# A change to a kernel

A Trainium2 kernel in raw Bass. Each change is traced through the code before it is run; then its result is given, and at the end why.

## The inputs

From the reference program:

~~~python
D_MODEL = 1024
BATCH = 1
SEQ = 512
DEPTH = 1
N_MIXERS = 2
N_META = 16
FOX_HEADS = 16
FOX_HEAD_DIM = D_MODEL // FOX_HEADS
FOX_Q_BLOCK = 128
HGRN_EXPAND = 128
HGRN_HEADS = D_MODEL // HGRN_EXPAND
HGRN_DK = HGRN_EXPAND
HGRN_DV = D_MODEL // HGRN_HEADS
HGRN_CHUNK = 64
FFN_HIDDEN = -(-8 * D_MODEL // (3 * 256)) * 256
N_FOX = (DEPTH + N_MIXERS - 1) // N_MIXERS
N_HGRN = DEPTH // N_MIXERS
EPS = 1e-6
GLA_HEADS = 4
GLA_DK = D_MODEL // 2 // GLA_HEADS
GLA_DV = D_MODEL // GLA_HEADS
GLA_GATE_RANK = 16
GLA_GATE_TAU = 16.0
GLA_CHUNK = 64
GLA_IN = 2 * GLA_HEADS * GLA_DK + GLA_HEADS * GLA_DV + GLA_GATE_RANK + GLA_HEADS * GLA_DV
MLA_HEADS = 8
MLA_NOPE = 128
MLA_ROPE = 64
MLA_V = D_MODEL // MLA_HEADS
MLA_Q_LORA = D_MODEL // 4
MLA_KV_LORA = D_MODEL // 8
MLA_IN = MLA_Q_LORA + MLA_KV_LORA + MLA_ROPE
MLA_SCALE = (MLA_NOPE + MLA_ROPE) ** -0.5
ROPE_THETA = 10000.0
Q_BLOCK = 128
MOE_GROUPS = 8
MOE_PER_GROUP = 8
MOE_EXPERTS = MOE_GROUPS * MOE_PER_GROUP
def setup_inputs(seed=0):
    out = dict(first_inputs(seed))
    for name, value in second_inputs(seed + 1).items():
        if name != "x":
            out[name + "_2"] = value
    return out
def setup_inputs(seed=0):
    import zlib
    import numpy as np
    out = dict(_drawn_inputs(seed))
    spreads = {}
    factors = {'attn_norm': 3.454, 'fox_q_norm': 5.936, 'fox_k_norm': 4.235, 'ffn_norm': 4.125}
    for name, (base, spread) in spreads.items():
        noise = np.random.default_rng([zlib.crc32(name.encode()), seed]).standard_normal(out[name].shape)
        drawn = base * np.exp(spread * noise) if base else spread * noise
        out[name] = __import__('jax').numpy.asarray(drawn.astype(out[name].dtype))
    for name, factor in factors.items():
        out[name] = (out[name] * factor).astype(out[name].dtype)
    return out
~~~

## The kernel

This version passes the check below. Parts that the changes do not touch are left out, as marked.

~~~python
from contextlib import ExitStack
import concourse.bass as bass
from concourse import mybir
F32 = mybir.dt.float32
F32R = mybir.dt.float32r
I32 = mybir.dt.int32
U32 = mybir.dt.uint32
ALU = mybir.AluOpType
ACT = mybir.ActivationFunctionType
AX = mybir.AxisListType.X
P = 128
EPS = 1e-6
# ... lines 13 to 33 left out
def program(nc, x, meta_tokens, attn_norm, ffn_norm, final_norm, fox_w_in, fox_b_f, fox_q_norm, fox_k_norm,
            fox_w_out, ffn_w_in, ffn_w_out, attn_norm_2, ffn_norm_2, final_norm_2, gla_w_in, gla_w_gate,
            gla_b_gate, gla_out_norm, gla_w_o, moe_w_group, moe_w_expert, moe_w1, moe_w3, moe_w2, out):
    _, SEQ, D = x.shape
    META = meta_tokens.shape[0]
    T = SEQ // P
    KD = D // P
    HEADS = fox_b_f.shape[1]
    HD = D // HEADS
# ... lines 43 to 62 left out
    assert (META, HD, GK, GV, KF) == (16, 64, 128, 256, 2) and KD == 8 and T == 4
    c_dram = nc.dram_tensor("c_dram", [HEADS, L], F32)
    with ExitStack() as ctx:
# ... lines 66 to 70 left out
        def bank(b, n=1):
            return ps[:, b * 512:(b + n) * 512]
# ... lines 73 to 80 left out
        mkv = sb("mkv", 2 * D)
        arena, arenar = with_halves("arena", 6144, 0, 6144)
# ... lines 83 to 118 left out
        qkvg = big[:, :].rearrange("p (t n) -> p t n", t=T)
# ... lines 120 to 132 left out
        CB = L + SEQ - P
# ... lines 134 to 138 left out
        PT = [[wring[:, tail + 2 * CB + (2 * i + e) * SEQ:tail + 2 * CB + (2 * i + e + 1) * SEQ] for e in range(2)] for i in range(2)]
        PTm = [[arena[0:META, 3712 + 2 * CB + (2 * i + e) * P:3712 + 2 * CB + (2 * i + e + 1) * P] for e in range(2)] for i in range(2)]
# ... lines 141 to 160 left out
        kst = mkv[:, :].rearrange("p (h t d) -> p h t d", h=GH, t=T)
# ... lines 162 to 215 left out
        s_T = sem("probs_transposed")
        s_ptA = sem("probsT_out_act")
# ... lines 218 to 303 left out
        def add_tile(name, cols, parts, release=None, ends=None, hold=None):
# ... lines 305 to 309 left out
            if release is None:
                chunk_at[name] = len(chunks)
                for c in range(k if cols == 512 else 1):
                    chunks.append((name, c) if cols == 512 else (name, None))
                    if ends is None or c < k - 1 and cols == 512:
                        n_ck[0] += 1
                        released.append((s_ck, n_ck[0]))
                    else:
                        released.append(ends)
                release = hold or (s_lo, len(chunks))
            tile_names.append(name)
            tiles.append((slot, [(view[:, a:a + n, c:c + s.shape[2]], s) for a, n, c, s in parts], release))
# ... lines 322 to 324 left out
        for name, j in (("k", 0), ("f", 0), ("k", 1), ("q", 0), ("q", 1), ("g", 0), ("g", 1), ("v", 0), ("v", 1)):
            c0 = {"q": 0, "k": D, "v": 2 * D, "g": 3 * D, "f": 4 * D}[name] + j * 512
            if name == "f":
                unitsB += [("f", 0, 0, "D"), ("ft", 0, 0, "D")]
                chunk_at["f0"] = len(chunks)
                chunks.append(("f0", None))
                released.append((s_mB, len(unitsB) - 1))
                tile_at["f0"], tile_ready["f0"] = fweights, (s_wf, 16)
            else:
                if (name, j) in META_EARLY:
                    unitsB.append((name, j, T, "A"))
                unitsB += [(name, j, t, "A" if name == "g" else "AD"[t % 2]) for t in range(T)]
                ends = (s_mB, len(unitsB))
                if (name, j) == ("k", 0):
                    unitsB.append((name, j, T, "A"))
# ... lines 340 to 343 left out
            if (name, j) == ("k", 1):
                unitsB.append(("c", 0, 0, "D"))
            elif (name, j) == ("q", 0):
                unitsB += [("ct", 0, 0, "D"), ("cm", 0, 0, "D")]
        first_of = {v[:2]: u for u, v in reversed(list(enumerate(unitsB)))}
        unit_of = {v[:3]: u for u, v in enumerate(unitsB)}
# ... lines 350 to 357 left out
        for f0, f1 in halves:
# ... lines 359 to 361 left out
            for j in range(2):
                n_out += 4
                out_tiles[f0, j] = []
                for a in range(f0, f1, 8):
# ... lines 366 to 368 left out
                    out_tiles[f0, j].append((f"out{j}_{a}", a, n))
# ... lines 370 to 372 left out
        for name, c0, n in (("a", 2 * QK + D, 1), ("q", 0, 1), ("k", QK, 1), ("v", 2 * QK, 2), ("r", 2 * QK + D + RANK, 2)):
            for j in range(n):
                if name == "a":
                    unitsG.append((name, 0, 0, "D"))
                elif name != "r":
                    for t in range(T):
                        unitsG.append((name, j, t, {"q": "A", "k": "D", "v": "D"}[name]))
# ... lines 380 to 392 left out
        rtw = mkv[:, 0:KD * NR].rearrange("p (k n) -> p k n", k=KD)
# ... lines 394 to 470 left out
        OB, QB = 6, 7
# ... lines 472 to 479 left out
        def probsT_out(s, e):
            return s_ptA, 2 * s + e + 1
        block = ctx.enter_context(nc.Block())
        at13 = [big[:, 0:4096], big[:, 6144:10240], wring[:, 0:4096], wring[:, 4096:8192], big[:, 12288:16384], hT_t[:, :]]
        at2 = [big[:, 4096:6144], big[:, 10240:12288], wring[:, tail:tail + 2048], wring[:, tail + 2048:tail + 4096], mkv[:, :]]
# ... lines 485 to 554 left out
        def _(sp):
# ... lines 556 to 563 left out
            for w, (slot, dmas, release) in enumerate(tiles):
# ... lines 565 to 594 left out
            def gate_up_in(e, j, last=None):
# ... lines 596 to 598 left out
                for g, src in enumerate((W1, W3)):
# ... lines 600 to 644 left out
        def _(act):
# ... lines 646 to 652 left out
            for i, v in enumerate((fox_q_norm, fox_k_norm)):
                for e in range(2):
                    act.dma_start(gain_rows[rows + i:rows + i + 1, e * HD:(e + 1) * HD], v).then_inc(s_gin, 16)
# ... lines 656 to 687 left out
            def proj_out(tile):
                for u, (name, j, t, eng) in enumerate(unitsB):
                    if eng == "A" and (name, j) == tile:
# ... lines 691 to 695 left out
                        if t == T:
                            for g in range(4):
                                last = act.copy(mkv[0:META, o - D + g * P:o - D + (g + 1) * P], bank(u % 8)[32 * g:32 * g + META, 0:P])
                            last.then_inc(s_eA, 1)
                        else:
                            act.copy(qkvg[:, t, o:o + 512], bank(u % 8)).then_inc(s_eA, 1)
            g_at = chunk_at["g0"]
            def before_chunk(c):
# ... lines 704 to 715 left out
                if 0 <= n < 2 * T:
                    headsq(n, qkvg[:, n % T, n // T * D:(n // T + 1) * D])
                elif n == 2 * T:
                    headsq(n, mkv[0:META, 0:D], META)
# ... lines 720 to 749 left out
            def pt_out(s):
                i = s % T
                for e in range(2):
# ... lines 753 to 755 left out
                    if i < T - 1:
                        act.copy(PTm[s % 2][e], ptmbank(i, e))
# ... lines 758 to 760 left out
                    act.copy(PT[s % 2][e][:, 0:P * (i + 1)], ptbank(e)[:, 0:P * (i + 1)]).then_inc(s_ptA, 1)
# ... lines 762 to 807 left out
            def gla_proj_out(kind):
                for u, (name, j, t, eng) in enumerate(unitsG):
# ... lines 810 to 831 left out
            def before_gla(c):
# ... lines 833 to 840 left out
                for h, (j, k) in enumerate(HEAD_AT):
# ... lines 842 to 993 left out
        def _(pe):
# ... lines 995 to 1028 left out
            def project(units, first, name, j, n, hTl, moving, sA, sD, done):
                mine = [u for u, v in enumerate(units) if v[:2] == (name, j) and v[2] < T]
# ... lines 1031 to 1059 left out
            def meta_rows(name, j):
                u = unit_of[name, j, T]
                free(unitsB, u, s_eA, s_eD)
                for k in range(KD):
                    for g in range(4):
                        last = pe.matmul(bank(u % 8)[32 * g:32 * g + META, 0:P], hTm[:, k, :], tile_at[f"{name}{j}"][:, k, g * P:(g + 1) * P],
                                         start=(k == 0), stop=(k == KD - 1), skip_group_check=True)
# ... lines 1067 to 1077 left out
            def in_groups(o, w, hTl):
                for a in range(0, KD, 4):
                    for n, half in enumerate((hTl, hTh)):
                        for g in range(4):
                            last = pe.matmul(o[g * C:(g + 1) * C, :], w[:, a + g, :], half[a + g].bitcast(F32), start=(a == 0 and n == 0),
                                             stop=(a == 4 and n == 1), skip_group_check=True)
                return last
            def forget_by_token():
                u = first_of["ft", 0]
                pe.wait_ge(s_eD, evacs(unitsB, u - 1))
                pe.wait_ge(s_sel, 1)
                for t in range(T):
                    last = pe.matmul(bank(u % 8)[:, t * HEADS:(t + 1) * HEADS], fT[:, t * P:(t + 1) * P], sel[:, :], start=True, stop=True)
                last.then_inc(s_mB, 1)
            def cumulated():
                pe.wait_ge(s_lf, 4)
                u = first_of["c", 0]
                free(unitsB, u, s_eA, s_eD)
                b = bank(u % 8)
                H = HEADS
                for t in range(T):
                    o = b[:, t * H:(t + 1) * H]
                    pe.matmul(o, ones[0:META, :], zf[0:META, T * H:(T + 1) * H], start=True, stop=False)
                    for j in range(t):
                        pe.matmul(o, ones[:, :], zf[:, j * H:(j + 1) * H], start=False, stop=False)
                    pe.matmul(o, tri[:, :], zf[:, t * H:(t + 1) * H], start=False, stop=True)
                pe.matmul(b[0:META, T * H:(T + 1) * H], tri[0:META, 0:META], zf[0:META, T * H:(T + 1) * H],
                          start=True, stop=True).then_inc(s_mB, 1)
            def decay_rows():
                u = first_of["ct", 0]
                pe.wait_ge(s_c, 1)
                free(unitsB, u, s_eA, s_eD)
                for t in range(T):
                    last = pe.transpose(bank(u % 8)[0:HEADS, t * P:(t + 1) * P], ncc[:, t * HEADS:(t + 1) * HEADS], ident[:, :])
                last.then_inc(s_mB, 1)
                free(unitsB, u + 1, s_eA, s_eD)
                pe.transpose(bank((u + 1) % 8)[0:HEADS, 0:META], ncc[0:META, T * HEADS:(T + 1) * HEADS],
                             ident[0:META, 0:META]).then_inc(s_mB, 1)
            def meta_keys():
                pe.wait_ge(s_kam, 1)
                pe.wait_ge(s_eA, evacs(unitsB, unit_of["v", 0, T - 2]))
                pe.wait_ge(s_eD, evacs(unitsB, unit_of["v", 0, T - 1]))
                for p in range(PAIRS):
                    last = pe.transpose(bank(3)[:, p * META:(p + 1) * META], mkv[0:META, p * P:(p + 1) * P], ident[0:META, 0:META])
                last.then_inc(s_qkt, 1)
            def qk(p, i):
                pe.wait_ge(s_stage, 2 * p + i + 1)
                if p and i:
                    pe.wait_ge(s_qkA, 2 * p + 2)
                elif p > 1:
                    pe.wait_ge(*probsT_out((p - 1) * T - 1, 1))
                b = bank(QB if p else 1 + i)
                for t in range(T):
                    last = pe.transpose(b[:, t * P:(t + 1) * P], (qa, ka)[i][:, t, :], ident[:, :])
                last.then_inc(s_qkt, 1)
            def scores(s):
                p, i = divmod(s, T)
                n = META + P * (i + 1)
                if i == 0:
                    pe.wait_ge(s_qkA, 2 * p + 3)
                if s >= 2:
                    pe.wait_ge(s_mx, 2 * (s - 1))
                if i == 0 and p:
                    pe.wait_ge(s_sp, p)
                mid = [0, n - P * ((i + 1) // 2), min(n, 512)] if i else [0, n]
                todo = [(s, a, b) for a, b in zip(mid, mid[1:])] + ([(s + 1, 512, L)] if i == T - 2 else [])
                for r, a, b in todo:
                    for e in range(2):
                        d = slice(e * HD, (e + 1) * HD)
                        last = pe.matmul(sbank(r, e, a, b), QT[p % 2][d, r % T * P:(r % T + 1) * P], KT[p % 2][d, a:b], start=True, stop=True)
                last.then_inc(s_S, 1)
            def ptrans(s):
                i = s % T
                for e in range(2):
                    pe.wait_ge(s_pn, 2 * s + e + 1)
                    if s:
                        pe.wait_ge(*probsT_out(s - 1, e))
                    if i == T - 1:
                        pe.wait_ge(s_qkA, min(2 * p + 5, 2 * PAIRS + 1))
                    v = Pb[s % 3][e]
                    pe.transpose(ptmbank(i, e), v[:, 0:META], ident[:, :])
                    for j in range(i + 1):
                        last = pe.transpose(ptbank(e)[:, P * j:P * (j + 1)], v[:, META + P * j:META + P * (j + 1)], ident[:, :])
# ... lines 1161 to 1180 stand in the diff
                    cumulated()
                elif name == "ct":
                    decay_rows()
                elif name == "f":
                    forget_by_head()
                else:
                    project(unitsB, (name, j) == ("k", 0), name, j, 0, hTl_first, name != "g", s_eA, s_eD, s_mB)
                    if (name, j) == ("k", 0):
                        meta_rows(name, j)
            def banks_free(units, sA, sD):
                pe.wait_ge(sA, sum(v[3] == "A" for v in units))
                pe.wait_ge(sD, sum(v[3] == "D" for v in units))
            pe.wait_ge(s_qkA, 3)
            scores(0)
            banks_free(unitsB, s_eA, s_eD)
            scores(1)
            for s in range(NS):
                p, i = divmod(s, T)
                if s + 2 < NS:
                    scores(s + 2)
                if s:
                    pv(s - 1)
                if i == 0 and p + 1 < PAIRS:
                    qk(p + 1, 0)
                ptrans(s)
                if i == 0 and p + 1 < PAIRS:
                    qk(p + 1, 1)
            pv(NS - 1)
            def output_sums(group, items, banks_ready, done=None, together=False):
                n = len(items)
                body = items[:n - CK_SLOTS] if together else items
                for i, (name, k, x, ready) in enumerate(body):
                    w = chunk(name, k)
                    if i == 0:
                        banks_ready()
                    for t in range(T):
                        if t == 0 or i == 0:
                            ready(t)
                        last = three(bank(4 * group + t), cut(x, t * P, (t + 1) * P), w, i == 0, i == n - 1)
                        if i == n - 1:
                            last.then_inc(s_mO, 1)
                    if i < n - 1:
                        last.then_inc(s_ck, 1)
                if together:
                    rest, ws = items[len(body):], []
                    for t in range(T):
                        for i, (name, k, _, ready) in enumerate(rest):
                            if t == 0:
                                ws.append(chunk(name, k))
                                ready(t)
                            w = ws[i]
                            last = three(bank(4 * group + t), cut(items[len(body) + i][2], t * P, (t + 1) * P), w,
                                         False, i == CK_SLOTS - 1)
                        last.then_inc(s_mO, 1)
            def attn_banks(j):
                if j == 0:
                    pe.wait_ge(s_mx, 2 * NS)
                else:
                    pe.wait_ge(*probsT_out(NS - 1, 1))
                    pe.wait_ge(s_prod, PAIRS)
            for j in range(2):
                output_sums(j, [(f"wo{j}", k, (hTh[k], hTl_first[k]), lambda t, k=k: pe.wait_ge(s_olo, k + 1)) for k in range(KD)],
                            lambda: attn_banks(j), together=j == 1)
            def rows_turned(t):
                pe.wait_ge(s_go, GH * (t + 1))
                if t == 0:
                    pe.wait_ge(s_S2, 6 * GH)
                elif t in (1, 3):
                    pe.wait_ge(s_rtD, 2 * (t - 1) if t == 1 else 4)
                for i in range(2):
                    for q in range(4):
                        k = 4 * i + q
                        last = pe.transpose(bank(ROW_BANKS[t][i])[:, q * P:(q + 1) * P], xn[:, t, k * P:(k + 1) * P], ident[:, :])
                    last.then_inc(s_rt, 1)
            def out_three(j, t, k, w):
                return three(bank(SUM_BANKS[j][t]), cut((hTh[k], hTl_later[k]), t * P, (t + 1) * P), w, k == 0, k == KD - 1)
            def out_projection(ahead_of_last):
                ws = []
                rows_turned(1)
                pe.wait_ge(s_S2, 7 * GH)
                for t in range(T):
                    for k in range(CK_SLOTS):
                        if t == 0:
                            ws.append(chunk("gwo0", k))
# ... lines 1265 to 1287 left out
                for t in range(T):
                    if t == T - 1:
                        ahead_of_last()
                    for k in range(KD - CK_SLOTS, KD):
                        if t == 0:
                            ws.append(chunk("gwo1", k))
# ... lines 1294 to 1325 left out
            for u, (name, j, t, eng) in enumerate(unitsG):
# ... lines 1327 to 1347 left out
            for j in range(2):
                for k in range(KD):
                    w = chunk(f"gr{j}", k)
                    for t in range(T):
                        if k == 0 and j == 0:
                            pe.wait_ge(s_gD, evacs(unitsG, max(u for u, v in enumerate(unitsG) if v[:3] == ("v", 0, t))))
# ... lines 1354 to 1371 left out
            def in_tile(t):
                for h in range(GH):
                    if t >= 2:
                        pe.wait_ge(s_go, (t - 2) * GH + (h | 1) + 1)
                    last = pe.matmul(obank(h, t), atm[:, h, t, :], gv[:, t, h * GV:(h + 1) * GV], start=(h % 2 == 0), stop=False,
                                     skip_group_check=True)
                    if t == 0:
                        last.then_inc(s_in, 1)
            def from_states(cs):
                for h in range(GH):
                    for c in cs:
                        rows = slice(c % 2 * CH, (c % 2 + 1) * CH)
                        pe.wait_ge(s_S2, (c - 1) * GH + h + 1)
                        pe.matmul(obank(h, c // 2)[rows, :], qiT[:, h, c * CH:(c + 1) * CH], St[:, h, c % 2, :],
                                  start=False, stop=(c % 2 == 1), skip_group_check=True).then_inc(s_in, 1)
# ... lines 1387 to 1422 left out
            def added_up(p, parts):
                for i, (m, v, at) in enumerate(parts):
                    n = v.shape[1]
                    last = pe.matmul(bank(LOGIT_BANKS[p])[:, at * EXPERTS:(at + n) * EXPERTS].rearrange("p (t n) -> p t n", t=n), m[:, :], v,
                                     start=(i == 0 and at == 0), stop=(i == len(parts) - 1), skip_group_check=True)
# ... lines 1428 to 1457 left out
            def gate_up(j, slot, r, ready):
                w13 = w13_slot(slot)
                o = bank(2 + j % 2)
                for k in range(KD):
# ... lines 1462 to 1464 left out
                    for i in range(4):
                        last = pe.matmul(o[i * C:(i + 1) * C, 0:2 * HG], xeT[:, k, r * C:(r + 1) * C], w[:, :, i // 2, :, i % 2],
                                         start=(k == 0), stop=(k == KD - 1), skip_group_check=True)
# ... lines 1468 to 1472 left out
            def hidden(j):
                for i in range(2):
                    r = slice(i * HG, (i + 1) * HG)
                    last = pe.matmul(bank(4)[r, 0:HG], mhid[j % 2], ident[:, r], start=True, stop=True, skip_group_check=True)
# ... lines 1477 to 1481 left out
            def down(j, slot):
                w2 = w2_slot(slot)
                for k in range(KF):
                    for n in range(4):
                        last = pe.matmul(bank(6 + j % 2)[n * C:(n + 1) * C, 0:YG], mhT[j % 2][:, k * C:(k + 1) * C], w2[:, k, n * YG:(n + 1) * YG],
                                         start=(k == 0), stop=(k == KF - 1), skip_group_check=True)
# ... lines 1488 to 1642 left out
        def _(dve):
# ... lines 1644 to 1690 left out
            dve.tensor_scalar(qgain, qgain, float(HD) ** -0.5, None, ALU.mult).then_inc(s_gain, 1)
# ... lines 1692 to 1699 left out
            for u, (name, j, t, eng) in enumerate(unitsB):
# ... lines 1701 to 1727 left out
                else:
                    o = {"q": 0, "k": D, "v": 2 * D}[name] + j * 512
                    dve.tensor_copy(qkvg[:, t, o:o + 512], b).then_inc(s_eD, 1)
                if (name, j, t) == ("q", 1, T - 1):
# ... lines 1732 to 1737 left out
                    dve.tensor_scalar(ssq[:, :], ssq[:, :], 1.0 / HD, EPS, ALU.mult, ALU.add).then_inc(s_rs, 1)
# ... lines 1739 to 1744 left out
            def rowmax(s):
# ... lines 1746 to 1754 left out
                for m, (a, b) in enumerate(cuts):
# ... lines 1756 to 1781 left out
            def gated(p):
# ... lines 1783 to 1785 left out
                dve.tensor_tensor(prod_o, bank(OB), gateT[p], ALU.mult).then_inc(s_prod, 1)
# ... lines 1787 to 1870 left out
            def gla_proj_out(kind, jj):
                for u, (name, j, t, eng) in enumerate(unitsG):
# ... lines 1873 to 1898 left out
            zl = max(u for u, v in enumerate(unitsG) if v[0] == "z")
# ... lines 1900 to 2223 left out
        def _(pool):
# ... lines 2225 to 2264 left out
            def stage(p, i):
                if p:
                    pool.wait_ge(s_qkt, 2 * (p - 1) + i + 2)
                for t in range(T):
                    src = qkvg[:, t, i * D + p * P:i * D + (p + 1) * P].rearrange("p (e d) -> p e d", e=2)
                    last = pool.tensor_tensor((qa, ka)[i][:, t, :].rearrange("p (e d) -> p e d", e=2), src,
                                              (rq, rk_)[i][:, t, 2 * p:2 * p + 2].unsqueeze(2).to_broadcast([P, 2, HD]), ALU.mult)
# ... lines 2272 to 2290 left out
            mk = mkv[0:META, 0:D].rearrange("p (h d) -> p h d", h=H)
            pool.tensor_tensor(mk, mk, rsq[0:META, 8 * H:9 * H].unsqueeze(2).to_broadcast([META, H, HD]), ALU.mult).then_inc(s_kam, 1)
# ... lines 2293 to 2315 left out
            kl = max(u for u, v in enumerate(unitsG) if v[0] == "k")
# ... lines 2317 to 2358 left out
def kernel(**inputs):
# ... lines 2360 to 2365 left out
    for name in _INS:
        a = _np.ascontiguousarray(inputs[name])
        arrays[f"in_{name}_dram"] = a
        args.append(nc.dram_tensor(f"in_{name}_dram", a.shape, _mybir.dt.from_np(a.dtype), kind="ExternalInput").ap())
    args.append(nc.dram_tensor("out_0_dram", inputs["x"].shape, _mybir.dt.float32, kind="ExternalOutput").ap())
# ... lines 2371 to 2373 left out
~~~

## The check

Each version is built for the chip and then run in the instruction-level simulator with its race detector on. The run must end, and the outputs must be finite and agree with the reference within bounds. A version can fail by a data race, a semaphore race, a deadlock, NaN or inf, wrong values, a read of memory that it has not written, or a refusal by the build. The simulator fills memory that was never written with NaN and refuses most reads of bytes that still belong to an earlier tile. The race detector takes semaphore waits and drains, with what follows from them, as order. Queue order serves between TensorE's matmuls and transposes, except in the row-tile case below; on another engine it does not order a compute instruction's write after an earlier compute instruction's read, whatever the distance. It also counts as data races, when nothing orders them, two engines on one PSUM bank and 32-partition quadrant, reads included; two matmuls from different row tiles of one tiling mode into one bank and quadrant; and two Pool instructions in which different Q7 cores both read or both write the same 16 partitions, the cores being counted from each operand's start partition. A wait on an engine's compute instruction covers its earlier compute instructions. Most reads of SBUF or PSUM bytes last written under another tensor's name are refused, padding included.

## Change 1, to the kernel above

~~~diff
--- before.py
+++ after.py
@@ -1161,20 +1161,27 @@
                     last.then_inc(s_T, 1)
             def pv(s):
                 p, i = divmod(s, T)
-                pe.wait_ge(*probsT_out(s, 0))
-                pe.wait_ge(*probsT_out(s, 1))
                 if i == 0 and p:
                     pe.wait_ge(s_prod, p)
-                for j in range(-1, i + 1):
-                    for e in range(2):
-                        h = 2 * p + e
-                        o = bank(OB)[e * HD:(e + 1) * HD, i * P:(i + 1) * P]
-                        if j < 0:
-                            last = pe.matmul(o, mkv[0:META, D + h * HD:D + (h + 1) * HD], PTm[s % 2][e], start=True, stop=False,
-                                             skip_group_check=True)
-                        else:
-                            last = pe.matmul(o, qkvg[:, j, 2 * D + h * HD:2 * D + (h + 1) * HD], PT[s % 2][e][:, P * j:P * (j + 1)],
-                                             start=False, stop=(j == i), skip_group_check=True)
+                js = range(-1, i + 1)
+                ahead = min(2, i + 1)
+                order = [(0, j) for j in js[:ahead]]
+                for n, j in enumerate(js):
+                    order.append((1, j))
+                    order += [(0, m) for m in js[ahead + n:ahead + n + 1]]
+                for n, (e, j) in enumerate(order):
+                    if n == 0:
+                        pe.wait_ge(*probsT_out(s, int(i == T - 1)))
+                    if (e, j) == (1, -1) and i < T - 1:
+                        pe.wait_ge(*probsT_out(s, 1))
+                    h = 2 * p + e
+                    o = bank(OB)[e * HD:(e + 1) * HD, i * P:(i + 1) * P]
+                    if j < 0:
+                        last = pe.matmul(o, mkv[0:META, D + h * HD:D + (h + 1) * HD], PTm[s % 2][e], start=True, stop=False,
+                                         skip_group_check=True)
+                    else:
+                        last = pe.matmul(o, qkvg[:, j, 2 * D + h * HD:2 * D + (h + 1) * HD], PT[s % 2][e][:, P * j:P * (j + 1)],
+                                         start=False, stop=(j == i), skip_group_check=True)
                 last.then_inc(s_pv, 1)
             for name, j in (("k", 0), ("f", 0), ("k", 1), ("c", 0), ("q", 0), ("ct", 0), ("q", 1), ("g", 0), ("g", 1), ("v", 0), ("v", 1)):
                 if name == "c":
~~~

### Trace

1. The single hunk is in `pv(s)`.
   - It removes the two opening waits on `probsT_out(s, 0)` and `probsT_out(s, 1)`. The `s_prod` wait now comes first.
   - It replaces the j-outer, e-inner loop with a prebuilt `order` of (e, j) pairs. At its head the wait is on `probsT_out(s, int(i == T - 1))`; for i < 3, a wait on `probsT_out(s, 1)` stands just before (1, -1).
   - The matmuls, their operands, their start and stop rules, bank OB = 6 and the final `s_pv` increment keep their text. No new buffer appears.

2. Order lists by hand, with T = 4.
   - i = 0: `js` = -1, 0 and `ahead` = min(2, 1) = 1. The order is (0,-1); n=0 adds (1,-1) and `js[1:2]` as (0,0); n=1 adds (1,0). That makes 4 entries.
   - i = 1: `ahead` = 2, giving (0,-1),(0,0),(1,-1),(0,1),(1,0),(1,1), which is 6 entries.
   - i = 2: (0,-1),(0,0),(1,-1),(0,1),(1,0),(0,2),(1,1),(1,2), which is 8 entries.
   - i = 3: (0,-1),(0,0),(1,-1),(0,1),(1,0),(0,2),(1,1),(0,3),(1,2),(1,3), which is 10 entries.
   - The old loop made 2·(i+2) matmuls: 4, 6, 8, 10. Nothing is missing or doubled, and slicing a `range` is legal. Within each e, j rises from -1 to i.

3. Is every e = 0 operand written before its read? For i < 3 the first wait is `s_ptA` ≥ 2s + 1. In `pt_out`, the e = 0 pass does `act.copy(PTm[s % 2][e], ptmbank(i, e))` and after it `act.copy(PT[s % 2][e][:, 0:P * (i + 1)], ...).then_inc(s_ptA, 1)`. That increment is number 2s + 1. A wait on a compute instruction covers the engine's earlier compute instructions, so both `PTm[s % 2][0]` and `PT[s % 2][0]` have landed. With s = 0 the wait is for 1; with s = 5 it is for 11, after ten increments from s = 0..4.

4. Is any e = 1 operand read before 2s + 2? In each list the first e = 1 pair is (1,-1), and `if (e, j) == (1, -1) and i < T - 1` places the wait ahead of that matmul. All later (1, j) follow on the same queue. `PT[s % 2][1]` and `PTm[s % 2][1]` are therefore guarded for i = 0, 1, 2.

5. What of i = 3, where the printed PTm copy is skipped by `if i < T - 1`? The branch that copies the meta rows then is in left-out lines 758 to 760, so which pass performs it cannot be read. The first wait there is `probsT_out(s, 1)` = 2s + 2, ahead of every matmul. It implies the removed 2s + 1 wait, since the count only rises. The full old guard is thus kept for i = 3, whichever pass makes the copies.

6. Removed waits as cover for something else: could the early e = 0 matmuls write bank 6 while ACT still reads PSUM for e = 1? ACT reads `ptbank(1)` and `ptmbank(i, 1)` at that time, and their definitions are left out. Bank 6 collects columns i·128..i·128+127 for i = 0..3 on all 128 partitions, so its 512 columns are all output. `ptbank` spans 512 columns at i = 3 and cannot share it.
   `ptmbank` at i = 3 is tied by `pe.wait_ge(s_qkA, ...)` to the drain of the `qk` bank, and i = 3 has its full wait anyway. For i < 3, the `j` transposes in `ptrans` leave columns 384 and up of `ptbank(e)` unused. A `ptmbank` in bank 6 would also make `ptrans` at i = 0 write a bank that `gated(p - 1)` reads, and `ptrans` has no `s_prod` wait. The printed lines point to another bank; the exact number stays unseen.

7. Does bank 6 still wait for its reader? DVE reads it in `dve.tensor_tensor(prod_o, bank(OB), gateT[p], ALU.mult).then_inc(s_prod, 1)`. `pe.wait_ge(s_prod, p)` stands before all matmuls of i = 0. For p = 0, `banks_free(unitsB, s_eA, s_eD)` precedes the loop and covers the projection evacuations. That ordering holds.

8. Accumulation bits: (0,0) now runs before the start=True of (1,-1) at i ≥ 1. Does that start erase the bits of e = 0? The Trainium skill's page on PSUM says a first matmul clears bits over its 2 KiB bank on only the 32-partition quadrants it writes. e = 0 writes partitions 0–63 (quadrants 0, 1) and e = 1 writes 64–127 (quadrants 2, 3). The clear at (1,-1) misses e = 0's partial sums. The clear at (0,-1) for i = 1 takes away bits of finished columns 0–127 while keeping their data. No two open groups meet in a quadrant.

9. Row tiles: the meta matmul contracts 16 partitions from 0 and the others contract 128 from 0. The pair (0,-1),(0,0) becomes adjacent in one bank half. Both start at row 0, so there is no pair of different row tiles of one tiling mode. `cumulated()` has the same neighbours, `ones[0:META, :]` with 16 rows followed by 128 rows into one output. The skill's TensorE page says MATMULs start and complete in program order, so the sums build up in sequence. The fp32 sum per element takes its j in the old order, leaving values unchanged.

10. The end signal: the last entry is (1, i) in all four lists, so `last.then_inc(s_pv, 1)` still falls on the final matmul and covers all reads of PT and PTm. One increment per s remains. The reuse of `PT[s % 2]` and DVE's reading of bank 6 lose nothing.

11. Deadlock and counts: the swap of the `s_prod` and `s_ptA` waits has no PE instruction between them, and the e = 1 wait only moves later. No wait on a higher value is added. `s_ptA` is raised by ACT in order in the printed lines, so no rival increment appears.
   Afterwards `ptrans(s + 1)` waits on `probsT_out(s, e)` itself, and `qk` with i = 0 and p > 1 waits on `probsT_out((p - 1) * T - 1, 1)`. `attn_banks(0)` follows `pv(NS - 1)`, which has i = 3 and the full wait.

12. Weighing: every read keeps a producer wait, the i = 3 case keeps the stronger one, and the interleaved groups lie in different quadrants. The riskiest new access is the e = 0 pair of matmuls issued before ACT finishes e = 1. It is closed by the PTm copy preceding the incrementing PT copy in `pt_out`, and by the wait at (1, -1). The remaining doubt is the unseen bank of `ptmbank`. The forecast is a pass.

Verdict before the run: it passes the check (chance of passing: 93 in 100).

### Result

The version passed the check.

## Why change 1 passed

A near version failed with a data race:

~~~text
RaceCondition: Single-core race (core 0)
READ(arena) without proper synchronization with prior op WRITE(arena) which is Activation instruction #170, but this READ is only synchronized with Activation instructions through #169.
Prior Instruction I-885 : ACT TensorCopy wait:S[probs_transposed]>=8 out=[dt.float32@arena_set+5792:[[6144, 16], [1, 256]]] in=[dt.float32@ps_set+3712:[[4096, 16], [1, 256]]] 
[cut]
~~~

From that version to this one:

~~~diff
--- before.py
+++ after.py
@@ -1172,6 +1172,6 @@
                 for n, (e, j) in enumerate(order):
                     if n == 0:
-                        pe.wait_ge(*probsT_out(s, 0))
-                    if (e, j) == (1, -1):
+                        pe.wait_ge(*probsT_out(s, int(i == T - 1)))
+                    if (e, j) == (1, -1) and i < T - 1:
                         pe.wait_ge(*probsT_out(s, 1))
                     h = 2 * p + e
~~~

The weakest place is the last query tile of a pair, i = 3. There `if i < T - 1` skips the per-e copy of `PTm`.

The near version's message shows what happens instead. One ACT copy, waiting on `probs_transposed` >= 8, writes 16 rows by 256 columns at `arena` +5792. With L = 528, CB = 912, so `PTm` starts at 3712 + 1824 = 5536. An offset of 256 is slot 1, e = 0, and 256 columns cover both e. The count 8 = 2·3 + 2 fits s = 3. So both meta halves are copied together, after both transposes.

The near version waited only on `probsT_out(s, 0)`, that is s_ptA >= 7, before reading `PTm[1][0]`. That ordered ACT only through #169, while the copy is #170. The race's reader is likely the (0, -1) matmul.

The passing line `pe.wait_ge(*probsT_out(s, int(i == T - 1)))` waits for 8 there, as the removed pair of waits did. For i < 3 each e has its own `PTm` copy before its counted `PT` copy, so the split waits suffice.

The deciding rule, from the check and the message, is that a wait covers ACT only through the increment waited for.

On a chip. No chip run of this version is shown, and a pass in the simulator leaves that open.

The trace in hindsight. The forecast was right. Step 5 decided it: at i = 3 the first wait is 2s + 2, ahead of every matmul. Step 5 left open which pass copies the meta rows, since those lines are left out, and its argument did not need it; the message supplies it, one 256-column copy for both e. Step 6 left the bank of `ptmbank` open. The message gives source column 3712 = 7·512 + 128, so bank 7 at i = 3, not bank 6; its place for smaller i is still not printed, and the pass shows only that no race was found there. Step 12 named the early e = 0 pair generally, while the near version failed in the i = 3 case.

To carry over. When one wait on a pair of producers is split so that consumers start earlier, check each loop trip where the producer takes another branch, since one copy may there write both halves and be covered only by the later count.
